# A change to a kernel

A Trainium2 kernel in Tile. Each change is traced through the code before it is run; then its result is given, and at the end why.

## The inputs

From the reference program:

~~~python
D_MODEL = 2048
BATCH = 1
SEQ = 256
DEPTH = 1
RWKV_HEAD_DIM = 64
RWKV_HEADS = (D_MODEL // 2) // RWKV_HEAD_DIM
RWKV_DIM = RWKV_HEADS * RWKV_HEAD_DIM
DECAY_LORA = 64
ICLR_LORA = 64
GATE_LORA = 160
ATTN_HEAD_DIM = 64
ATTN_Q_HEADS = (D_MODEL // 2) // ATTN_HEAD_DIM
ATTN_KV_HEADS = max(1, ATTN_Q_HEADS // 8)
ATTN_GROUP = ATTN_Q_HEADS // ATTN_KV_HEADS
WINDOW = 128
FFN_DIM = 4 * D_MODEL
NORM_EPS = 1e-6
RWKV_GN_EPS = 64e-5
N_BRANCHES = 2
RWKV_COLS = 3 * RWKV_DIM + DECAY_LORA + ICLR_LORA + GATE_LORA
ATTN_Q_COLS = ATTN_Q_HEADS * ATTN_HEAD_DIM
ATTN_KV_COLS = ATTN_KV_HEADS * ATTN_HEAD_DIM
ATTN_COLS = ATTN_Q_COLS + 2 * ATTN_KV_COLS
GATE_COLS = N_BRANCHES * D_MODEL
IN_COLS = RWKV_COLS + ATTN_COLS + GATE_COLS
kernel_name = "hybrid_rwkv7_swa_sink_alibi_block"
_first_inputs = setup_inputs
~~~

The reference program's inputs, by name, type and shape:

~~~text
x: float32 [1, 256, 2048]
c: float32 [1, 2048]
w_ada: float32 [1, 2048, 12288]
b_ada: float32 [1, 12288]
norm1_gain: float32 [1, 2048]
w_in: float32 [1, 2048, 8736]
b_in: float32 [1, 8736]
rwkv_mix: float32 [1, 3360]
rwkv_w0: float32 [1, 1024]
rwkv_w2: float32 [1, 64, 1024]
rwkv_a0: float32 [1, 1024]
rwkv_a2: float32 [1, 64, 1024]
rwkv_g2: float32 [1, 160, 1024]
rwkv_k_k: float32 [1, 1024]
rwkv_k_a: float32 [1, 1024]
rwkv_r_k: float32 [1, 16, 64]
rwkv_ln_w: float32 [1, 1024]
rwkv_ln_b: float32 [1, 1024]
attn_sinks: float32 [1, 16]
w_branch_rwkv: float32 [1, 1024, 2048]
w_branch_attn: float32 [1, 1024, 2048]
w_out: float32 [1, 2048, 2048]
norm2_gain: float32 [1, 2048]
w_up: float32 [1, 2048, 8192]
w_down: float32 [1, 8192, 2048]
final_gain: float32 [2048]
~~~

## The kernel

This version passes the check below. Parts that the changes do not touch are left out, as marked.

~~~python
import math
from contextlib import ExitStack
import numpy as np
import concourse.bass as bass
import concourse.tile as tile
from concourse import mybir
from concourse._compat import with_exitstack
F32 = mybir.dt.float32
F32R = mybir.dt.float32r
AF = mybir.ActivationFunctionType
ALU = mybir.AluOpType
AX = mybir.AxisListType
PSUM = bass.MemoryType.PSUM
P = 128
T = 256
D = 2048
KC = D // P
C = 1024
FFN = 4 * D
HQ = 16
WIN = 128
L = 64
RAWB = 3
RATE_BG = 0.55
RATES = [1.0, 1.25, 1.25, 1.8]
NCH = T // L
NORM_EPS = 1e-6
GN_EPS = 64e-5
KAPPA = -math.exp(-0.5)
O_R, O_K, O_V, O_WD, O_GD = 0, 1024, 2048, 3072, 3200
O_Q, O_AK, O_GR, O_GA = 3360, 4384, 4640, 6688
K_ID, K_BO, K_MT, K_B2, K_LV, K_DI, K_RS, K_ON, K_I16 = 0, 128, 256, 384, 386, 450, 834, 1094, 1222
K_N = 1478
def _constants():
    k = np.zeros((P, K_N), np.float32)
    p = np.arange(P)
    k[:, K_ID:K_ID + P] = np.eye(P)
    k[:, K_BO:K_BO + P] = (p[:, None] // L) == (p[None, :] // L)
    s = (p % L)[:, None]
    t = np.arange(L)[None, :]
    k[:, K_MT:K_MT + L] = t > s
    k[:, K_MT + L:K_MT + 2 * L] = t >= s
    k[:, K_B2:K_B2 + 2] = (p[:, None] // L) == np.arange(2)[None, :]
    tt_, ss_ = s, t
    k[:, K_LV:K_LV + L] = (tt_ // 32 == ss_ // 32) & ((tt_ // 16) % 2 == 1) & ((ss_ // 16) % 2 == 0)
    k[:, K_I16:K_I16 + 256] = np.eye(16).reshape(1, -1)
    q = p[:, None]
    j = np.arange(P)[None, :]
    far = np.float32(1e30)
    own = np.where(q >= j, q - j, far)
# ... lines 51 to 53 left out
    k[:, K_DI + P:K_DI + 2 * P] = np.where((dp >= 0) & (dp < WIN), dp, far)
    rs = np.ones((NCH, L + 1), np.float32)
    rs[:, 0] = 0
    k[:, K_RS:K_RS + NCH * (L + 1)] = rs.reshape(1, -1)
    k[:, K_ON:K_ON + P] = 1.0
    return k
@with_exitstack
def hybrid_block(ctx: ExitStack, tc, x, c, w_ada, b_ada, norm1_gain, w_in, b_in, rwkv_mix, rwkv_w0,
                 rwkv_w2, rwkv_a0, rwkv_a2, rwkv_g2, rwkv_k_k, rwkv_k_a, rwkv_r_k, rwkv_ln_w,
                 rwkv_ln_b, attn_sinks, w_branch_rwkv, w_branch_attn, w_out, norm2_gain, w_up,
                 w_down, final_gain, consts, out):
    nc = tc.nc
    V, S, G, TE = nc.vector, nc.scalar, nc.gpsimd, nc.tensor
    const = ctx.enter_context(tc.tile_pool(name="const", bufs=1))
    wp = ctx.enter_context(tc.tile_pool(name="wp", bufs=2))
    hp = ctx.enter_context(tc.tile_pool(name="hp", bufs=1))
    mm = ctx.enter_context(tc.tile_pool(name="mm", bufs=3, space=PSUM))
    gv = ctx.enter_context(tc.tile_pool(name="gv", bufs=1, space=PSUM))
    ax = ctx.enter_context(tc.tile_pool(name="ax", bufs=4, space=PSUM))
    uid = [0]
    def nm(s):
        uid[0] += 1
        return f"{s}_{uid[0]}"
    def ps_mm():
        return mm.tile([P, 512], F32, tag="mm", name=nm("mm"))
    def ps_ax():
        return ax.tile([P, 512], F32, tag="ax", name=nm("ax"))
    kt = const.tile([P, K_N], F32, name="kt")
    nc.sync.dma_start(kt[:], consts)
    ident = kt[:, K_ID:K_ID + P]
    bones = kt[:, K_BO:K_BO + P]
    ones = kt[:, K_ON:K_ON + P]
    colA = const.tile([P, P], F32, name="colA")
    colB = const.tile([P, 72], F32, name="colB")
    colC = const.tile([P, 96], F32, name="colC")
    cpad = const.tile([P, KC, 32], F32, name="cpad")
    omm = const.tile([P, 27], F32, name="omm")
    bom = const.tile([P, 27], F32, name="bom")
    sc1 = const.tile([P, KC], F32, name="sc1")
    sh1 = const.tile([P, KC], F32, name="sh1")
    sc2 = const.tile([P, KC], F32, name="sc2")
    sh2 = const.tile([P, KC], F32, name="sh2")
    gtc = const.tile([P, 2 * KC], F32, name="gtc")
    kam = const.tile([P, 8], F32, name="kam")
    sinkb = const.tile([P, HQ], F32, name="sinkb")
    A_BR, A_BL, A_BQ, A_BK, A_BG, A_MX, A_ML, A_G1, A_C = 0, 24, 27, 35, 37, 69, 93, 96, 112
    B_W0, B_A0, B_KK, B_KA, B_RK, B_LW, B_LB, B_G2 = 0, 8, 16, 24, 32, 40, 48, 56
    st_ctx = ExitStack()
    st = st_ctx.enter_context(tc.tile_pool(name="st", bufs=1, reuse_waits="tile"))
    rowA = st.tile([P, P], F32, name="rowA")
    rowB = st.tile([P, P], F32, name="rowB")
    rowC = st.tile([96, P], F32, name="rowC")
    G.memset(rowA[:], 0.0)
    G.memset(cpad[:], 0.0)
    def rows(dst, r0, src, n):
        nc.sync.dma_start(dst[r0:r0 + n, :], src.rearrange("(a b) -> a b", b=P))
    rows(rowA, A_C, c, 16)
    rows(rowA, A_G1, norm1_gain, 16)
    xt = st.tile([P, 2, D], F32, name="xt")
    for tb in range(2):
        nc.sync.dma_start(xt[:, tb, :], x[tb * P:(tb + 1) * P, :])
    rows(rowC, 0, b_ada, 96)
    rows(rowA, A_BR, b_in[0:3328], 26)
    nc.sync.dma_start(rowA[26:27, 0:32], b_in[3328:3360].rearrange("(a b) -> a b", a=1))
    rows(rowA, A_BQ, b_in[O_Q:O_Q + 42 * P], 42)
    rows(rowA, A_MX, rwkv_mix[0:3328], 26)
    nc.sync.dma_start(rowA[95:96, 0:32], rwkv_mix[3328:3360].rearrange("(a b) -> a b", a=1))
    for r0, src, n in ((B_W0, rwkv_w0, 8), (B_A0, rwkv_a0, 8), (B_KK, rwkv_k_k, 8),
                       (B_KA, rwkv_k_a, 8), (B_RK, rwkv_r_k, 8), (B_LW, rwkv_ln_w, 8),
                       (B_LB, rwkv_ln_b, 8), (B_G2, norm2_gain, 16)):
        rows(rowB, r0, src, n)
    nc.sync.dma_start(sinkb[:], attn_sinks.rearrange("(a b) -> a b", a=1).broadcast_to([P, HQ]))
    for row, colt, n in ((rowA, colA, P), (rowC, colC, 96), (rowB, colB, 72)):
        pa = ps_ax()
        TE.transpose(pa[:, 0:n], row[0:n, :], kt[0:n, K_ID:K_ID + n])
        V.tensor_copy(colt[:], pa[:, 0:n])
    S.activation(cpad[:, :, 0], colA[:, A_C:A_C + KC], AF.Sigmoid)
    V.tensor_tensor(cpad[:, :, 0], cpad[:, :, 0], colA[:, A_C:A_C + KC], op=ALU.mult)
    V.tensor_scalar(kam[:], colB[:, B_KA:B_KA + 8], -1.0, 1.0, op0=ALU.mult, op1=ALU.add)
    V.tensor_scalar(omm[:], colA[:, A_MX:A_MX + 27], -1.0, 1.0, op0=ALU.mult, op1=ALU.add)
    V.tensor_tensor(bom[:], omm[:], colA[:, 0:27], op=ALU.mult)
    def ada_part(seg, part, dst, gain=None, pool=None):
        col0 = seg * D + part * 512
        pg = gv.tile([P, 512], F32, tag="gv", name=nm("gv"))
        for q in range(4):
            if pool is None:
                t = wp.tile([P, 4, 512], F32, tag="raw", bufs=RAWB, name=nm("ada"))
            else:
                t = pool.tile([P, 4, 512], F32, tag="ada", bufs=4, name=nm("ada"))
            nc.sync.dma_start(t[:], w_ada[q * 512:(q + 1) * 512, col0:col0 + 512]
                              .rearrange("(a p) n -> p a n", p=P))
            for a in range(4):
                TE.matmul(pg[32 * a:32 * a + 32, :], lhsT=cpad[:, 4 * q + a, :], rhs=t[:, a, :],
                          start=(q == 0), stop=(q == 3))
            yield
        acc = wp.tile([P, 512], F32, tag="acc", bufs=1, name=nm("acc"))
        S.copy(acc[:], pg[:])
        ps = ps_ax()
        for j in range(4):
            TE.matmul(ps[:, j:j + 1], lhsT=acc[:, j * P:(j + 1) * P], rhs=ones[:, 0:1], start=True, stop=True)
        o = dst[:, 4 * part:4 * part + 4]
        k0 = seg * KC + 4 * part
        V.tensor_tensor(o, ps[:, 0:4], colC[:, k0:k0 + 4], op=ALU.add)
        if gain is not None:
            V.scalar_tensor_tensor(o, in0=o, scalar=1.0, in1=gain[:, 4 * part:4 * part + 4],
                                   op0=ALU.add, op1=ALU.mult)
    def ada_vec(seg, dst, gain=None):
        for part in range(4):
            yield from ada_part(seg, part, dst, gain)
    def drain(g):
        for _ in g:
            pass
    def rows_of(dst, wide, cols):
        V.tensor_copy(wide[:], cols.unsqueeze(2).broadcast_to([P, KC, P]))
        for j in range(4):
            ps = ps_ax()
            for i in range(4):
                TE.matmul(ps[:, i * P:(i + 1) * P], lhsT=wide[:, 4 * j + i, :], rhs=ident, start=True, stop=True)
            S.copy(dst[:, j * 512:(j + 1) * 512], ps[:])
    bg, side = [], []
    rate = {"bg": 0.0, "side": 0.0}
    owed = {"bg": 0.0, "side": 0.0}
    def advance(queue):
        while queue:
            try:
                next(queue[0])
                return
            except StopIteration:
                queue.pop(0)
    def pulse():
        for n, queue in (("bg", bg), ("side", side)):
            owed[n] += rate[n]
            while owed[n] >= 1.0:
                owed[n] -= 1.0
                advance(queue)
    def finish(queue):
        while queue:
            advance(queue)
    def split(raw, n, width):
        step = max(1, 1024 // width)
        for a in range(0, n, step):
            m = min(step, n - a)
            hi = wp.tile([P, m, width], F32R, tag="whi", bufs=4, name=nm("whi"))
            lo = wp.tile([P, m, width], F32R, tag="wlo", bufs=4, name=nm("wlo"))
            S.copy(hi[:], raw[:, a:a + m, :])
            V.tensor_tensor(lo[:], raw[:, a:a + m, :], hi[:].bitcast(F32), op=ALU.subtract)
            yield a, m, hi, lo
    def feed(ps, w, kblocks, k0, nk, c0, widths, xh, xl):
        width = sum(widths)
        raw = wp.tile([P, nk, width], F32, tag="raw", bufs=RAWB, name=nm("raw"))
        nc.sync.dma_start(raw[:], w.rearrange("(kc p) n -> p kc n", p=P)[:, k0:k0 + nk, c0:c0 + width])
        for a, n, hi, lo in split(raw, nk, width):
            for kk in range(n):
                k = k0 + a + kk
                o = 0
                for j, m in enumerate(widths):
                    for i, (wt, xx) in enumerate(((hi, xh), (hi, xl), (lo, xh))):
                        TE.matmul(ps[0:m, j * T:(j + 1) * T], lhsT=wt[:, kk, o:o + m], rhs=xx[:, k, :],
                                  start=(k == 0 and i == 0 and j == 0), stop=(k == kblocks - 1 and i == 2),
                                  skip_group_check=True)
                    o += m
        pulse()
    def cols_product(w, kblocks, c0, widths, xh, xl):
        ps = ps_mm()
        for k0 in range(0, kblocks, 8):
            feed(ps, w, kblocks, k0, 8, c0, widths, xh, xl)
        return ps
    def rows_product(w, kb0, kblocks, c0, uh, ul):
        pss = [ps_mm(), ps_ax()]
        wv = w.rearrange("(kc p) n -> p kc n", p=P)
        for k0 in range(0, kblocks, 4):
            raw = wp.tile([P, 4, 512], F32, tag="raw", bufs=RAWB, name=nm("raw"))
            nc.sync.dma_start(raw[:], wv[:, kb0 + k0:kb0 + k0 + 4, c0:c0 + 512])
            for a, n, hi, lo in split(raw, 4, 512):
                for kk in range(n):
                    k = k0 + a + kk
                    for tb in range(2):
                        sl = slice(tb * P, (tb + 1) * P)
                        for i, (uu, wt) in enumerate(((uh, hi), (uh, lo), (ul, hi))):
                            TE.matmul(pss[tb][:], lhsT=uu[:, k, sl], rhs=wt[:, kk, :],
                                      start=(k == 0 and i == 0), stop=(k == kblocks - 1 and i == 2))
            pulse()
        return pss
    st_s = st.tile([P, 8], F32, name="st_s")
    sq = st.tile([P, D], F32, name="sq")
    xnT = st.tile([P, KC, T], F32, name="xnT")
    def rstd_of(dst, ss, n, eps):
        V.tensor_scalar(dst, ss, 1.0 / n, eps, op0=ALU.mult, op1=ALU.add)
        S.activation(dst, dst, AF.Sqrt)
        V.reciprocal(dst, dst)
    for tb in range(2):
        S.activation(sq[:], xt[:, tb, :], AF.Square, accum_out=st_s[:, tb:tb + 1])
    rstd_of(st_s[:, 2:4], st_s[:, 0:2], D, NORM_EPS)
    S.activation(xt[:, 0, :], xt[:, 0, :], AF.Copy, scale=st_s[:, 2:3])
    V.tensor_scalar(xt[:, 1, :], xt[:, 1, :], st_s[:, 3:4], None, op0=ALU.mult)
    for k2 in range(KC // 2):
        ps = ps_ax()
        for i in range(2):
            for tb in range(2):
                k = 2 * k2 + i
                TE.transpose(ps[:, i * T + tb * P:i * T + (tb + 1) * P], xt[:, tb, k * P:(k + 1) * P], ident)
        S.copy(xnT[:, 2 * k2:2 * k2 + 2, :].rearrange("p a b -> p (a b)"), ps[:])
    hA = hp.tile([P, KC, T], F32R, tag="hA", name="h_hi")
    hB = hp.tile([P, KC, T], F32R, tag="hB", name="h_lo")
    first = [(O_WD, ps_mm), (O_AK, ps_mm), (O_Q, ps_mm), (O_Q + 256, ps_ax), (O_Q + 512, ps_ax), (O_Q + 768, ps_ax)]
    early = {}
    for part in range(4):
        drain(ada_part(1, part, sc1, colA[:, A_G1:A_G1 + KC], st))
        drain(ada_part(0, part, sh1, None, st))
        for k in range(4 * part, 4 * part + 4):
            V.tensor_scalar(xnT[:, k, :], xnT[:, k, :], sc1[:, k:k + 1], sh1[:, k:k + 1],
                            op0=ALU.mult, op1=ALU.add)
            S.copy(hA[:, k, :], xnT[:, k, :])
            V.tensor_tensor(hB[:, k, :], xnT[:, k, :], hA[:, k, :].bitcast(F32), op=ALU.subtract)
        for c0, mk in first:
            if part == 0:
                early[c0] = mk()
            feed(early[c0], w_in, KC, 4 * part, 4, c0, [P, P], hA, hB)
    st_ctx.close()
    mx_ctx = ExitStack()
    mx = mx_ctx.enter_context(tc.tile_pool(name="mx", bufs=1, reuse_waits="tile"))
    def shifted(dst, ps, m, j):
        mix, om = colA[0:m, A_MX + j:A_MX + j + 1], omm[0:m, j:j + 1]
        S.activation(dst[:, 1:T], ps[:, 1:T], AF.Identity, bias=colA[0:m, j:j + 1], scale=om)
        S.activation(dst[:, 0:1], ps[:, 0:1], AF.Identity, bias=bom[0:m, j:j + 1], scale=om)
        V.scalar_tensor_tensor(dst[:, 1:T], in0=ps[:, 0:T - 1], scalar=mix, in1=dst[:, 1:T],
                               op0=ALU.mult, op1=ALU.add)
    tw = mx.tile([P, T], F32, name="tw")
    sgd = mx.tile([P, T], F32, name="sgd")
    sgd2 = mx.tile([32, T], F32, name="sgd2")
    ps = early[O_WD]
    shifted(tw, ps[:, 0:T], P, 24)
    S.activation(tw[0:L, :], tw[0:L, :], AF.Tanh)
    shifted(sgd, ps[:, T:2 * T], P, 25)
    S.activation(sgd[:], sgd[:], AF.Sigmoid)
    def tl(tag, shape=(T,), bufs=1, dt=F32):
        return mx.tile([P] + list(shape), dt, tag=tag, bufs=bufs, name=nm(tag))
    sgx = tl("sgx", (NCH, L + 1))
    G.memset(sgx[:, :, 0:1], 0.0)
    sbd = [[tl(f"sbd{i}{j}", (P,)) for j in range(2)] for i in range(2)]
    for i in range(2):
        for j in range(2):
            G.memset(sbd[i][j][:], 0.0)
    HS = [slice(0, L), slice(L, 2 * L)]
    def c4(t):
        return t.rearrange("p (c t) -> p c t", c=NCH)
    def chunk(c):
        return slice(c * L, (c + 1) * L)
    def rwkv(ss, inp):
        ar = tl("ar", (2, NCH, 2, L))
        tt = tl("tt", (8, 2, P))
        tok = {n: tl(n, (2, 2, P)) for n in ("vt", "bt", "kt")}
        gT = tl("gT", (2, T))
        bv = tl("bv", (2, T))
        g4 = tl("g4", (2, 8))
        scr = tc.dram_tile([2, 8, L, L], F32, name=nm("scr"))
        for i in range(2):
            b = 2 * ss + i
            rT, kT, vT = inp["r", i], inp["k", i], inp["v", i]
            def col(o):
                return colB[:, o + b:o + b + 1]
            lw = tl("lw", (3, P))
            cl = slice(b * P, (b + 1) * P)
            nc.sync.dma_start(lw[0:L, 0, :], rwkv_w2[:, cl])
            nc.sync.dma_start(lw[L:P, 0, :], rwkv_a2[:, cl])
            nc.sync.dma_start(lw[:, 1, :], rwkv_g2[0:P, cl])
            nc.sync.dma_start(lw[0:32, 2, :], rwkv_g2[P:P + 32, cl])
            p1 = ps_ax()
            TE.matmul(p1[:, 0:T], lhsT=lw[0:L, 0, :], rhs=tw[0:L, :], start=True, stop=True)
            p2 = ps_ax()
            TE.matmul(p2[:, 0:T], lhsT=lw[L:P, 0, :], rhs=tw[L:P, :], start=True, stop=True)
            p3 = ps_ax()
            TE.matmul(p3[:, 0:T], lhsT=lw[:, 1, :], rhs=sgd[:], start=True, stop=False)
            TE.matmul(p3[:, 0:T], lhsT=lw[0:32, 2, :], rhs=sgd2[:], start=False, stop=True)
            S.activation(sgx[:, :, 1:], c4(p1[:, 0:T]), AF.Sigmoid, bias=col(B_W0), scale=1.0)
            aT = tl("aT")
            S.activation(aT[:], p2[:, 0:T], AF.Sigmoid, bias=col(B_A0), scale=1.0)
            S.copy(gT[:, i, :], p3[:, 0:T])
            cs = tl("cs", (NCH, L + 1))
            V.tensor_tensor_scan(cs[:].rearrange("p c t -> p (c t)"), data0=kt[:, K_RS:K_RS + NCH * (L + 1)],
                                 data1=sgx[:].rearrange("p c t -> p (c t)"), initial=0.0, op0=ALU.mult, op1=ALU.add)
            gi = g4[:, i, :]
            V.tensor_copy(gi[:, 0:NCH], cs[:, :, 32])
            V.tensor_tensor(cs[:], cs[:], gi[:, 0:NCH].unsqueeze(2).broadcast_to([P, NCH, L + 1]), op=ALU.subtract)
            eP = tl("eP", (NCH, L + 1))
            S.activation(eP[:], cs[:], AF.Exp, scale=KAPPA)
            eN = tl("eN")
            S.activation(c4(eN[:]), cs[:, :, 1:], AF.Exp, scale=-KAPPA)
            V.tensor_tensor(gi[:, 4:7], cs[:, 0:3, L], gi[:, 1:4], op=ALU.add)
            S.activation(gi[:, 4:7], gi[:, 4:7], AF.Exp, scale=KAPPA)
            kk = tl("kk")
            S.activation(kk[:], kT[:], AF.Square, scale=col(B_KK))
            pn = ps_ax()
            for tb in range(2):
                TE.matmul(pn[:, 2 * tb:2 * tb + 2], lhsT=kk[:, tb * P:(tb + 1) * P], rhs=kt[:, K_B2:K_B2 + 2],
# ... lines 349 to 398 left out
        vt, bt, ktk = tok["vt"], tok["bt"], tok["kt"]
# ... lines 400 to 431 left out
        W = tl("W", (8, L))
# ... lines 433 to 445 left out
        W = tl("W", (8, L))
# ... lines 447 to 460 left out
        for c in range(NCH):
            cp, p = c // 2, c % 2
            R = HS[p]
# ... lines 464 to 507 left out
        for i in range(2):
# ... lines 509 to 531 left out
            V.tensor_tensor(yrl[:, b, :], yo[:], yrh[:, b, :].bitcast(F32), op=ALU.subtract)
    def keyed(ss):
        got = {}
        for name, off, a_b in (("k", O_K, 8), ("r", O_R, 0), ("v", O_V, 16)):
            ps = cols_product(w_in, KC, off + ss * 256, [P, P], hA, hB)
            for i in range(2):
                b = 2 * ss + i
                t = tl(f"in_{name}{i}")
                shifted(t, ps[:, i * T:(i + 1) * T], P, a_b + b)
                got[name, i] = t
        side.append(rwkv(ss, got))
    W3 = 3 * P
    def attention(qb, qT, sT):
        kv = (2 * qb) // 8
        m = tl("m", (20,), 4)
        for hh in range(2):
            hs = slice(hh * L, (hh + 1) * L)
            ps = ps_ax()
            TE.matmul(ps[:, 0:P], lhsT=qT[hs, 0:P], rhs=kd[hs, kv, 0:P], start=True, stop=True)
            TE.matmul(ps[:, P:W3], lhsT=qT[hs, P:T], rhs=kd[hs, kv, :], start=True, stop=True)
            V.scalar_tensor_tensor(sT[:, hh, :], in0=kt[:, K_DI:K_DI + W3],
                                   scalar=-(2.0 ** (-(2 * qb + hh + 1) / 2.0)), in1=ps[:, 0:W3],
                                   op0=ALU.mult, op1=ALU.add)
        yield
        V.tensor_reduce(m[:, 0:2], sT[:, :, 0:P], axis=AX.X, op=ALU.max)
        V.tensor_reduce(m[:, 2:4], sT[:, :, P:W3], axis=AX.X, op=ALU.max)
        sk = sinkb[:, 2 * qb:2 * qb + 2].rearrange("p (o h) -> p o h", o=1).broadcast_to([P, 2, 2])
        def m2(i):
            return m[:, 4 * i:4 * i + 4].rearrange("p (o h) -> p o h", o=2)
        V.tensor_tensor(m2(0), m2(0), sk, op=ALU.max)
        V.tensor_scalar(m[:, 4:8], m[:, 0:4], -1.0, None, op0=ALU.mult)
        V.tensor_tensor(m2(2), sk, m2(0), op=ALU.subtract)
        S.activation(m[:, 8:12], m[:, 8:12], AF.Exp)
        for n in range(2):
            for hh in range(2):
                o = sT[:, hh, 0:P] if n == 0 else sT[:, hh, P:W3]
                i = 2 * n + hh
                S.activation(o, o, AF.Exp, bias=m[:, 4 + i:5 + i], scale=1.0, accum_out=m[:, 12 + i:13 + i])
        V.tensor_tensor(m[:, 12:16], m[:, 12:16], m[:, 8:12], op=ALU.add)
        V.reciprocal(m[:, 16:20], m[:, 12:16])
        for n in range(2):
            for hh in range(2):
                o = sT[:, hh, 0:P] if n == 0 else sT[:, hh, P:W3]
                i = 16 + 2 * n + hh
                V.tensor_scalar(o, o, m[:, i:i + 1], None, op0=ALU.mult)
        yield
        po = ps_ax()
        pTs = tl("dd", (2, W3))
        for hh in range(2):
            pt = ps_ax()
            for kb in range(3):
                TE.transpose(pt[:, kb * P:(kb + 1) * P], sT[:, hh, kb * P:(kb + 1) * P], ident)
            pT = pTs[:, hh, :]
            S.copy(pT, pt[:, 0:W3])
            hs = slice(hh * L, (hh + 1) * L)
            vs = slice(kv * L, (kv + 1) * L)
            TE.matmul(po[hs, 0:P], lhsT=vtok[:, 0, vs], rhs=pT[:, 0:P], start=True, stop=True)
            for kb in range(2):
                TE.matmul(po[hs, P:T], lhsT=vtok[:, kb, vs], rhs=pT[:, (1 + kb) * P:(2 + kb) * P],
                          start=(kb == 0), stop=(kb == 1))
        S.copy(yh[:, qb, :], po[:, 0:T])
        V.tensor_tensor(yl[:, qb, :], po[:, 0:T], yh[:, qb, :].bitcast(F32), op=ALU.subtract)
    def zipped(gens):
        gens = list(gens)
        while gens:
            for g in list(gens):
                try:
                    next(g)
                except StopIteration:
                    gens.remove(g)
            yield
    yh = tl("yh", (8, T), dt=F32R)
    yl = tl("yl", (8, T), dt=F32R)
    kd = tl("vt", (2, T))
    kvf = tl("bt", (2, T))
    vtok = tl("kt", (2, P))
    ps = early[O_AK]
    for i in range(2):
        S.activation(kvf[:, i, :], ps[:, i * T:(i + 1) * T], AF.Identity, bias=colA[:, A_BK + i:A_BK + i + 1], scale=1.0)
    for kv in range(2):
        for hh in range(2):
            G.tensor_copy(kd[HS[hh], kv, :], kvf[HS[kv], 0, :])
    ps = ps_ax()
    for kb in range(2):
        TE.transpose(ps[:, kb * P:(kb + 1) * P], kvf[:, 1, kb * P:(kb + 1) * P], ident)
    S.copy(vtok[:].rearrange("p a b -> p (a b)"), ps[:, 0:2 * P])
    for q2 in range(4):
        ps = early[O_Q + q2 * 256]
        qT = tl(("gT", "bv")[q2 % 2], (2, T))
        for i in range(2):
            bq = A_BQ + 2 * q2 + i
            V.tensor_scalar(qT[:, i, :], ps[:, i * T:(i + 1) * T], colA[:, bq:bq + 1], 0.125,
                            op0=ALU.add, op1=ALU.mult)
        def pair(q2=q2, qT=qT):
            sT = tl("tt", (2, 2, W3))
            yield from zipped([attention(2 * q2 + i, qT[:, i], sT[:, i]) for i in range(2)])
        side.append(pair())
    bg.append(ada_vec(2, gtc[:, 0:KC]))
    bg.append(ada_vec(4, sc2, colB[:, B_G2:B_G2 + KC]))
    bg.append(ada_vec(3, sh2))
    ma = tl("ma", (KC, T))
    def flat(t, g=0):
        return t[:, 2 * g:2 * g + 2, :].rearrange("p a b -> p (a b)")
    def gate(o_g, a_b, g):
        ps = cols_product(w_in, KC, o_g + g * 256, [P, P], hA, hB)
        t = tl("gr", (2, T), 8)
        for i in range(2):
            bc = a_b + 2 * g + i
            S.activation(t[:, i, :], ps[:, i * T:(i + 1) * T], AF.Sigmoid, bias=colA[:, bc:bc + 1], scale=1.0)
        return t
    rate["bg"] = RATE_BG
    rate["side"] = RATES[0]
    ps = cols_product(w_in, KC, O_WD + 256, [32], hA, hB)
    shifted(sgd2, ps[0:32, 0:T], 32, 26)
    S.activation(sgd2[:], sgd2[:], AF.Sigmoid)
    keyed(0)
    gas = [gate(O_GA, A_BG + 16, g) for g in range(4)]
    for g in range(8):
        ps = cols_product(w_branch_attn, 8, g * 256, [P, P], yh, yl)
        if g < 4:
            V.tensor_tensor(flat(ma, g), ps[:], flat(gas[g]), op=ALU.mult)
        else:
            S.copy(flat(ma, g), ps[:])
    yrh = tl("yh", (8, T), dt=F32R)
    yrl = tl("yl", (8, T), dt=F32R)
    rate["side"] = RATES[1]
    keyed(1)
    for g in range(4, 8):
        t = gate(O_GA, A_BG + 16, g)
        V.tensor_tensor(flat(ma, g), flat(ma, g), flat(t), op=ALU.mult)
    keyed(2)
    rate["side"] = RATES[2]
    grs = [gate(O_GR, A_BG, g) for g in range(4)]
    keyed(3)
    rate["side"] = RATES[3]
    grs += [gate(O_GR, A_BG, g) for g in range(4, 8)]
    print("side left", len(side))
    finish(side)
    mhi = hp.tile([P, KC, T], F32R, tag="hA", name="m_hi")
    mlo = hp.tile([P, KC, T], F32R, tag="hB", name="m_lo")
    for g in range(8):
        ps = cols_product(w_branch_rwkv, 8, g * 256, [P, P], yrh, yrl)
        o = flat(grs[g])
        V.tensor_tensor(o, ps[:], o, op=ALU.mult)
        V.tensor_tensor(o, o, flat(ma, g), op=ALU.add)
        S.copy(flat(mhi, g), o)
        V.tensor_tensor(flat(mlo, g), o, flat(mhi, g).bitcast(F32), op=ALU.subtract)
    mx_ctx.close()
    ml = ctx.enter_context(tc.tile_pool(name="ml", bufs=1, reuse_waits="tile"))
    x1 = ml.tile([P, 2, D], F32, name="x1")
    for tb in range(2):
        nc.sync.dma_start(x1[:, tb, :], x[tb * P:(tb + 1) * P, :])
    acc = ml.tile([P, 2, D], F32, name="accd")
    x1T = ml.tile([P, KC, T], F32, tag="ug", bufs=2, name="x1T")
    wide = ml.tile([P, KC, P], F32, tag="fg", name="wide1")
    gt1 = ml.tile([P, D], F32, tag="gt", name="gt1")
    rows_of(gt1, wide, gtc[:, 0:KC])
    ss2 = ml.tile([P, 16], F32, name="ss2")
    for cg in range(4):
        pss = rows_product(w_out, 0, KC, cg * 512, mhi, mlo)
        print('bg left', len(bg)) if cg == 3 else None
        cs_ = slice(cg * 512, (cg + 1) * 512)
        for tb in range(2):
            t = ml.tile([P, 512], F32, tag="tt", bufs=2, name=nm("tt"))
            V.tensor_tensor(t[:], pss[tb][:], gt1[:, cs_], op=ALU.mult)
            V.tensor_tensor(x1[:, tb, cs_], x1[:, tb, cs_], t[:], op=ALU.add)
            S.activation(t[:], x1[:, tb, cs_], AF.Square, accum_out=ss2[:, tb * 4 + cg:tb * 4 + cg + 1])
        for k2 in range(2):
            ps = ps_ax()
            for i in range(2):
                k = cg * 4 + k2 * 2 + i
                for tb in range(2):
                    TE.transpose(ps[:, i * T + tb * P:i * T + (tb + 1) * P], x1[:, tb, k * P:(k + 1) * P], ident)
            k = cg * 4 + k2 * 2
            S.copy(x1T[:, k:k + 2, :].rearrange("p a b -> p (a b)"), ps[:])
    finish(bg)
    V.tensor_reduce(ss2[:, 8:10], ss2[:, 0:8].rearrange("p (a b) -> p a b", a=2), axis=AX.X, op=ALU.add)
    rstd_of(ss2[:, 10:12], ss2[:, 8:10], D, NORM_EPS)
    rb = ml.tile([P, 2, P], F32, name="rb")
    S.copy(rb[:], ss2[:, 10:12].unsqueeze(2).broadcast_to([P, 2, P]))
    ps = ps_ax()
    for tb in range(2):
        TE.matmul(ps[:, tb * P:(tb + 1) * P], lhsT=rb[:, tb, :], rhs=ident, start=True, stop=True)
    rbc = ml.tile([P, T], F32, name="rbc")
    S.copy(rbc[:], ps[:, 0:T])
    hA = hp.tile([P, KC, T], F32R, tag="hA", name="h2_hi")
    hB = hp.tile([P, KC, T], F32R, tag="hB", name="h2_lo")
    for k in range(KC):
        V.scalar_tensor_tensor(x1T[:, k, :], in0=x1T[:, k, :], scalar=sc2[:, k:k + 1], in1=rbc[:],
                               op0=ALU.mult, op1=ALU.mult)
        S.activation(hA[:, k, :], x1T[:, k, :], AF.Identity, bias=sh2[:, k:k + 1], scale=1.0)
        V.scalar_tensor_tensor(hB[:, k, :], in0=x1T[:, k, :], scalar=sh2[:, k:k + 1],
                               in1=hA[:, k, :].bitcast(F32), op0=ALU.add, op1=ALU.subtract)
    bg.append(ada_vec(5, gtc[:, KC:]))
    rate['bg'] = 0.4
    NG = 8
    def up(g):
        u = ml.tile([P, 2, 8, T], F32R, tag="ug", bufs=2, name=nm("u"))
        for c2 in range(4):
            ps = cols_product(w_up, KC, g * 1024 + c2 * 256, [P, P], hA, hB)
            t = ml.tile([P, 512], F32, tag="tt", bufs=2, name=nm("tt"))
            uh = u[:, 0, 2 * c2:2 * c2 + 2, :].rearrange("p a b -> p (a b)")
            ul = u[:, 1, 2 * c2:2 * c2 + 2, :].rearrange("p a b -> p (a b)")
            S.activation(t[:], ps[:], AF.Relu)
            V.tensor_tensor(t[:], t[:], t[:], op=ALU.mult)
            S.copy(uh, t[:])
            V.tensor_tensor(ul, t[:], uh.bitcast(F32), op=ALU.subtract)
        return u
    def down(g, u):
        for cg in range(4):
            cs_ = slice(cg * 512, (cg + 1) * 512)
            pss = rows_product(w_down, g * 8, 8, cg * 512, u[:, 0], u[:, 1])
            for tb in range(2):
# ... lines 745 to 748 left out
                if g == NG - 1:
# ... lines 750 to 752 left out
                    t = ml.tile([P, 512], F32, tag="tt", bufs=2, name=nm("tt"))
# ... lines 754 to 756 left out
    for g in range(NG):
        nxt = up(g + 1) if g + 1 < NG else None
        if g == NG - 2:
            finish(bg)
            wide = ml.tile([P, KC, P], F32, tag="fg", name="wide2")
            gt2 = ml.tile([P, D], F32, tag="gt", name="gt2")
            rows_of(gt2, wide, gtc[:, KC:])
            fg = ml.tile([P, D], F32, tag="fg", name="fg")
# ... lines 765 to 769 left out
    for tb in range(2):
# ... lines 771 to 777 left out
_INS = ['x', 'c', 'w_ada', 'b_ada', 'norm1_gain', 'w_in', 'b_in', 'rwkv_mix', 'rwkv_w0', 'rwkv_w2',
# ... lines 779 to 781 left out
def kernel(**inputs):
# ... lines 783 to 786 left out
    for name in _INS:
# ... lines 788 to 794 left out
        args.append(nc.dram_tensor(f"in_{name}_dram", a.shape, mybir.dt.from_np(a.dtype), kind="ExternalInput").ap())
    k = _constants()
    arrays["consts_dram"] = k
    args.append(nc.dram_tensor("consts_dram", k.shape, F32, kind="ExternalInput").ap())
    args.append(nc.dram_tensor("out_0_dram", (T, D), F32, kind="ExternalOutput").ap())
# ... lines 800 to 804 left out
~~~

## The check

Each version is built for the chip and then run in the instruction-level simulator with its race detector on. The run must end, and the outputs must be finite and agree with the reference within bounds. A version can fail by a data race, a semaphore race, a deadlock, NaN or inf, wrong values, a read of memory that it has not written, or a refusal by the build. The simulator fills memory that was never written with NaN and refuses most reads of bytes that still belong to an earlier tile. Tile gives a tile its slot at its first write; tiles of one tag take their slots in the order in which the code first writes them, while other ready work may be reordered; a deadlock over slots is found when the kernel is built. The race detector takes semaphore waits and drains, with what follows from them, as order. Queue order serves between TensorE's matmuls and transposes, except in the row-tile case below; on another engine it does not order a compute instruction's write after an earlier compute instruction's read, whatever the distance. It also counts as data races, when nothing orders them, two engines on one PSUM bank and 32-partition quadrant, reads included; two matmuls from different row tiles of one tiling mode into one bank and quadrant; and two Pool instructions in which different Q7 cores both read or both write the same 16 partitions, the cores being counted from each operand's start partition. A wait on an engine's compute instruction covers its earlier compute instructions. Most reads of SBUF or PSUM bytes last written under another tensor's name are refused, padding included.

## Change 1, to the kernel above

~~~diff
--- before.py
+++ after.py
@@ -21,7 +21,9 @@
 WIN = 128
 L = 64
 RAWB = 3
-RATE_BG = 0.55
+RATE_BG = 0.6
+RATE_ADA = 1.0
+NGA = 8
 RATES = [1.0, 1.25, 1.25, 1.8]
 NCH = T // L
 NORM_EPS = 1e-6
@@ -67,8 +69,7 @@
     const = ctx.enter_context(tc.tile_pool(name="const", bufs=1))
     wp = ctx.enter_context(tc.tile_pool(name="wp", bufs=2))
     hp = ctx.enter_context(tc.tile_pool(name="hp", bufs=1))
-    mm = ctx.enter_context(tc.tile_pool(name="mm", bufs=3, space=PSUM))
-    gv = ctx.enter_context(tc.tile_pool(name="gv", bufs=1, space=PSUM))
+    mm = ctx.enter_context(tc.tile_pool(name="mm", bufs=4, space=PSUM))
     ax = ctx.enter_context(tc.tile_pool(name="ax", bufs=4, space=PSUM))
     uid = [0]
     def nm(s):
@@ -98,20 +99,22 @@
     sinkb = const.tile([P, HQ], F32, name="sinkb")
     A_BR, A_BL, A_BQ, A_BK, A_BG, A_MX, A_ML, A_G1, A_C = 0, 24, 27, 35, 37, 69, 93, 96, 112
     B_W0, B_A0, B_KK, B_KA, B_RK, B_LW, B_LB, B_G2 = 0, 8, 16, 24, 32, 40, 48, 56
-    st_ctx = ExitStack()
-    st = st_ctx.enter_context(tc.tile_pool(name="st", bufs=1, reuse_waits="tile"))
-    rowA = st.tile([P, P], F32, name="rowA")
-    rowB = st.tile([P, P], F32, name="rowB")
-    rowC = st.tile([96, P], F32, name="rowC")
+    mx_ctx = ExitStack()
+    mx = mx_ctx.enter_context(tc.tile_pool(name="mx", bufs=1, reuse_waits="tile"))
+    def tl(tag, shape=(T,), bufs=1, dt=F32):
+        return mx.tile([P] + list(shape), dt, tag=tag, bufs=bufs, name=nm(tag))
+    rowA = tl("vt", (P,))
+    rowB = tl("bt", (P,))
+    rowC = tl("kt", (P,))
     G.memset(rowA[:], 0.0)
     G.memset(cpad[:], 0.0)
     def rows(dst, r0, src, n):
         nc.sync.dma_start(dst[r0:r0 + n, :], src.rearrange("(a b) -> a b", b=P))
     rows(rowA, A_C, c, 16)
     rows(rowA, A_G1, norm1_gain, 16)
-    xt = st.tile([P, 2, D], F32, name="xt")
+    xt = [tl(n, (D,)) for n in ("yh", "yl")]
     for tb in range(2):
-        nc.sync.dma_start(xt[:, tb, :], x[tb * P:(tb + 1) * P, :])
+        nc.sync.dma_start(xt[tb][:], x[tb * P:(tb + 1) * P, :])
     rows(rowC, 0, b_ada, 96)
     rows(rowA, A_BR, b_in[0:3328], 26)
     nc.sync.dma_start(rowA[26:27, 0:32], b_in[3328:3360].rearrange("(a b) -> a b", a=1))
@@ -132,34 +135,46 @@
     V.tensor_scalar(kam[:], colB[:, B_KA:B_KA + 8], -1.0, 1.0, op0=ALU.mult, op1=ALU.add)
     V.tensor_scalar(omm[:], colA[:, A_MX:A_MX + 27], -1.0, 1.0, op0=ALU.mult, op1=ALU.add)
     V.tensor_tensor(bom[:], omm[:], colA[:, 0:27], op=ALU.mult)
-    def ada_part(seg, part, dst, gain=None, pool=None):
-        col0 = seg * D + part * 512
-        pg = gv.tile([P, 512], F32, tag="gv", name=nm("gv"))
+    def ada_sum(acc, n, dst, c0, seg, gain):
+        ps = ps_ax()
+        for j in range(n):
+            TE.matmul(ps[:, j:j + 1], lhsT=acc[:, j * P:(j + 1) * P], rhs=ones[:, 0:1], start=True, stop=True)
+        o = dst[:, c0:c0 + n]
+        V.tensor_tensor(o, ps[:, 0:n], colC[:, seg * KC + c0:seg * KC + c0 + n], op=ALU.add)
+        if gain is not None:
+            V.scalar_tensor_tensor(o, in0=o, scalar=1.0, in1=gain[:, c0:c0 + n], op0=ALU.add, op1=ALU.mult)
+    def ada_tile(seg, part, q):
+        t = wp.tile([P, 4, 512], F32, tag="raw", bufs=RAWB, name=nm("ada"))
+        nc.sync.dma_start(t[:], w_ada[q * 512:(q + 1) * 512, seg * D + part * 512:seg * D + (part + 1) * 512]
+                          .rearrange("(a p) n -> p a n", p=P))
+        return t
+    def ada_pe(seg, part, dst, gain):
+        pg = ps_ax()
         for q in range(4):
-            if pool is None:
-                t = wp.tile([P, 4, 512], F32, tag="raw", bufs=RAWB, name=nm("ada"))
-            else:
-                t = pool.tile([P, 4, 512], F32, tag="ada", bufs=4, name=nm("ada"))
-            nc.sync.dma_start(t[:], w_ada[q * 512:(q + 1) * 512, col0:col0 + 512]
-                              .rearrange("(a p) n -> p a n", p=P))
+            t = ada_tile(seg, part, q)
             for a in range(4):
                 TE.matmul(pg[32 * a:32 * a + 32, :], lhsT=cpad[:, 4 * q + a, :], rhs=t[:, a, :],
                           start=(q == 0), stop=(q == 3))
             yield
-        acc = wp.tile([P, 512], F32, tag="acc", bufs=1, name=nm("acc"))
+        acc = wp.tile([P, 512], F32, tag="acc", bufs=2, name=nm("acc"))
         S.copy(acc[:], pg[:])
-        ps = ps_ax()
-        for j in range(4):
-            TE.matmul(ps[:, j:j + 1], lhsT=acc[:, j * P:(j + 1) * P], rhs=ones[:, 0:1], start=True, stop=True)
-        o = dst[:, 4 * part:4 * part + 4]
-        k0 = seg * KC + 4 * part
-        V.tensor_tensor(o, ps[:, 0:4], colC[:, k0:k0 + 4], op=ALU.add)
-        if gain is not None:
-            V.scalar_tensor_tensor(o, in0=o, scalar=1.0, in1=gain[:, 4 * part:4 * part + 4],
-                                   op0=ALU.add, op1=ALU.mult)
+        ada_sum(acc, 4, dst, 4 * part, seg, gain)
+    def ada_dve(seg, part, dst, gain):
+        acc = wp.tile([P, 512], F32, tag="acc", bufs=2, name=nm("acc"))
+        for q in range(4):
+            t = ada_tile(seg, part, q)
+            for a in range(4):
+                ck = cpad[:, 4 * q + a, 0:1]
+                if q == 0 and a == 0:
+                    V.tensor_scalar(acc[:], t[:, a, :], ck, None, op0=ALU.mult)
+                else:
+                    V.scalar_tensor_tensor(acc[:], in0=t[:, a, :], scalar=ck, in1=acc[:],
+                                           op0=ALU.mult, op1=ALU.add)
+            yield
+        ada_sum(acc, 4, dst, 4 * part, seg, gain)
     def ada_vec(seg, dst, gain=None):
         for part in range(4):
-            yield from ada_part(seg, part, dst, gain)
+            yield from ada_dve(seg, part, dst, gain)
     def drain(g):
         for _ in g:
             pass
@@ -198,25 +213,25 @@
             S.copy(hi[:], raw[:, a:a + m, :])
             V.tensor_tensor(lo[:], raw[:, a:a + m, :], hi[:].bitcast(F32), op=ALU.subtract)
             yield a, m, hi, lo
-    def feed(ps, w, kblocks, k0, nk, c0, widths, xh, xl):
-        width = sum(widths)
+    def feed(w, k0, nk, c0, blocks, xh, xl, begin, end):
+        width = sum(m for _, _, m in blocks)
         raw = wp.tile([P, nk, width], F32, tag="raw", bufs=RAWB, name=nm("raw"))
         nc.sync.dma_start(raw[:], w.rearrange("(kc p) n -> p kc n", p=P)[:, k0:k0 + nk, c0:c0 + width])
         for a, n, hi, lo in split(raw, nk, width):
             for kk in range(n):
                 k = k0 + a + kk
                 o = 0
-                for j, m in enumerate(widths):
+                for ps, j, m in blocks:
                     for i, (wt, xx) in enumerate(((hi, xh), (hi, xl), (lo, xh))):
                         TE.matmul(ps[0:m, j * T:(j + 1) * T], lhsT=wt[:, kk, o:o + m], rhs=xx[:, k, :],
-                                  start=(k == 0 and i == 0 and j == 0), stop=(k == kblocks - 1 and i == 2),
+                                  start=(k == begin and i == 0 and j == 0), stop=(k == end and i == 2),
                                   skip_group_check=True)
                     o += m
         pulse()
     def cols_product(w, kblocks, c0, widths, xh, xl):
         ps = ps_mm()
         for k0 in range(0, kblocks, 8):
-            feed(ps, w, kblocks, k0, 8, c0, widths, xh, xl)
+            feed(w, k0, 8, c0, [(ps, j, m) for j, m in enumerate(widths)], xh, xl, 0, kblocks - 1)
         return ps
     def rows_product(w, kb0, kblocks, c0, uh, ul):
         pss = [ps_mm(), ps_ax()]
@@ -234,44 +249,68 @@
                                       start=(k == 0 and i == 0), stop=(k == kblocks - 1 and i == 2))
             pulse()
         return pss
-    st_s = st.tile([P, 8], F32, name="st_s")
-    sq = st.tile([P, D], F32, name="sq")
-    xnT = st.tile([P, KC, T], F32, name="xnT")
+    st_s = tl("m", (20,), 4)
+    sq = tl("tt", (D,))
+    xnT = [tl("gr", (2, T), 8) for _ in range(KC // 2)]
     def rstd_of(dst, ss, n, eps):
         V.tensor_scalar(dst, ss, 1.0 / n, eps, op0=ALU.mult, op1=ALU.add)
         S.activation(dst, dst, AF.Sqrt)
         V.reciprocal(dst, dst)
     for tb in range(2):
-        S.activation(sq[:], xt[:, tb, :], AF.Square, accum_out=st_s[:, tb:tb + 1])
+        S.activation(sq[:], xt[tb][:], AF.Square, accum_out=st_s[:, tb:tb + 1])
     rstd_of(st_s[:, 2:4], st_s[:, 0:2], D, NORM_EPS)
-    S.activation(xt[:, 0, :], xt[:, 0, :], AF.Copy, scale=st_s[:, 2:3])
-    V.tensor_scalar(xt[:, 1, :], xt[:, 1, :], st_s[:, 3:4], None, op0=ALU.mult)
+    S.activation(xt[0][:], xt[0][:], AF.Copy, scale=st_s[:, 2:3])
+    V.tensor_scalar(xt[1][:], xt[1][:], st_s[:, 3:4], None, op0=ALU.mult)
     for k2 in range(KC // 2):
         ps = ps_ax()
         for i in range(2):
             for tb in range(2):
                 k = 2 * k2 + i
-                TE.transpose(ps[:, i * T + tb * P:i * T + (tb + 1) * P], xt[:, tb, k * P:(k + 1) * P], ident)
-        S.copy(xnT[:, 2 * k2:2 * k2 + 2, :].rearrange("p a b -> p (a b)"), ps[:])
+                TE.transpose(ps[:, i * T + tb * P:i * T + (tb + 1) * P], xt[tb][:, k * P:(k + 1) * P], ident)
+        S.copy(xnT[k2][:].rearrange("p a b -> p (a b)"), ps[:])
     hA = hp.tile([P, KC, T], F32R, tag="hA", name="h_hi")
     hB = hp.tile([P, KC, T], F32R, tag="hB", name="h_lo")
-    first = [(O_WD, ps_mm), (O_AK, ps_mm), (O_Q, ps_mm), (O_Q + 256, ps_ax), (O_Q + 512, ps_ax), (O_Q + 768, ps_ax)]
-    early = {}
+    ma = tl("ma", (KC, T))
+    def flat(t, g=0):
+        return t[:, 2 * g:2 * g + 2, :].rearrange("p a b -> p (a b)")
+    def modulated(part):
+        gemv = ada_pe if part == 0 else ada_dve
+        yield from gemv(1, part, sc1, colA[:, A_G1:A_G1 + KC])
+        yield from gemv(0, part, sh1, None)
+        for k in range(4 * part, 4 * part + 4):
+            t = xnT[k // 2][:, k % 2, :]
+            V.tensor_scalar(t, t, sc1[:, k:k + 1], sh1[:, k:k + 1], op0=ALU.mult, op1=ALU.add)
+            S.copy(hA[:, k, :], t)
+            V.tensor_tensor(hB[:, k, :], t, hA[:, k, :].bitcast(F32), op=ALU.subtract)
+    e_l, e_k = ps_mm(), ps_mm()
+    e_q = [ps_mm(), ps_ax(), ps_ax(), ps_ax()]
+    drain(modulated(0))
     for part in range(4):
-        drain(ada_part(1, part, sc1, colA[:, A_G1:A_G1 + KC], st))
-        drain(ada_part(0, part, sh1, None, st))
-        for k in range(4 * part, 4 * part + 4):
-            V.tensor_scalar(xnT[:, k, :], xnT[:, k, :], sc1[:, k:k + 1], sh1[:, k:k + 1],
-                            op0=ALU.mult, op1=ALU.add)
-            S.copy(hA[:, k, :], xnT[:, k, :])
-            V.tensor_tensor(hB[:, k, :], xnT[:, k, :], hA[:, k, :].bitcast(F32), op=ALU.subtract)
-        for c0, mk in first:
-            if part == 0:
-                early[c0] = mk()
-            feed(early[c0], w_in, KC, 4 * part, 4, c0, [P, P], hA, hB)
-    st_ctx.close()
-    mx_ctx = ExitStack()
-    mx = mx_ctx.enter_context(tc.tile_pool(name="mx", bufs=1, reuse_waits="tile"))
+        k0 = 4 * part
+        if part < 3:
+            bg.append(modulated(part + 1))
+            rate["bg"] = RATE_ADA
+        feed(w_in, k0, 4, O_WD, [(e_l, 0, P), (e_l, 1, P)], hA, hB, 0, KC - 1)
+        feed(w_in, k0, 4, O_AK, [(e_k, 0, P), (e_k, 1, P)], hA, hB, 0, KC - 1)
+        for q in range(2):
+            feed(w_in, k0, 4, O_Q + 512 * q, [(e_q[2 * q + a], j, P) for a in range(2) for j in range(2)],
+                 hA, hB, 0, KC - 1)
+        for g in range(0, NGA, 2):
+            ps = [ps_mm(), ps_ax()]
+            feed(w_in, k0, 4, O_GA + 256 * g, [(ps[a], j, P) for a in range(2) for j in range(2)],
+                 hA, hB, k0, k0 + 3)
+            for a in range(2):
+                o = flat(ma, g + a)
+                if part == 0:
+                    S.copy(o, ps[a][:])
+                else:
+                    V.tensor_tensor(o, ps[a][:], o, op=ALU.add)
+                if part == 3:
+                    for j in range(2):
+                        bc = A_BG + 16 + 2 * (g + a) + j
+                        o = ma[:, 2 * (g + a) + j, :]
+                        S.activation(o, o, AF.Sigmoid, bias=colA[:, bc:bc + 1], scale=1.0)
+        finish(bg)
     def shifted(dst, ps, m, j):
         mix, om = colA[0:m, A_MX + j:A_MX + j + 1], omm[0:m, j:j + 1]
         S.activation(dst[:, 1:T], ps[:, 1:T], AF.Identity, bias=colA[0:m, j:j + 1], scale=om)
@@ -281,13 +320,11 @@
     tw = mx.tile([P, T], F32, name="tw")
     sgd = mx.tile([P, T], F32, name="sgd")
     sgd2 = mx.tile([32, T], F32, name="sgd2")
-    ps = early[O_WD]
+    ps = e_l
     shifted(tw, ps[:, 0:T], P, 24)
     S.activation(tw[0:L, :], tw[0:L, :], AF.Tanh)
     shifted(sgd, ps[:, T:2 * T], P, 25)
     S.activation(sgd[:], sgd[:], AF.Sigmoid)
-    def tl(tag, shape=(T,), bufs=1, dt=F32):
-        return mx.tile([P] + list(shape), dt, tag=tag, bufs=bufs, name=nm(tag))
     sgx = tl("sgx", (NCH, L + 1))
     G.memset(sgx[:, :, 0:1], 0.0)
     sbd = [[tl(f"sbd{i}{j}", (P,)) for j in range(2)] for i in range(2)]
@@ -605,7 +642,7 @@
     kd = tl("vt", (2, T))
     kvf = tl("bt", (2, T))
     vtok = tl("kt", (2, P))
-    ps = early[O_AK]
+    ps = e_k
     for i in range(2):
         S.activation(kvf[:, i, :], ps[:, i * T:(i + 1) * T], AF.Identity, bias=colA[:, A_BK + i:A_BK + i + 1], scale=1.0)
     for kv in range(2):
@@ -616,7 +653,7 @@
         TE.transpose(ps[:, kb * P:(kb + 1) * P], kvf[:, 1, kb * P:(kb + 1) * P], ident)
     S.copy(vtok[:].rearrange("p a b -> p (a b)"), ps[:, 0:2 * P])
     for q2 in range(4):
-        ps = early[O_Q + q2 * 256]
+        ps = e_q[q2]
         qT = tl(("gT", "bv")[q2 % 2], (2, T))
         for i in range(2):
             bq = A_BQ + 2 * q2 + i
@@ -629,9 +666,6 @@
     bg.append(ada_vec(2, gtc[:, 0:KC]))
     bg.append(ada_vec(4, sc2, colB[:, B_G2:B_G2 + KC]))
     bg.append(ada_vec(3, sh2))
-    ma = tl("ma", (KC, T))
-    def flat(t, g=0):
-        return t[:, 2 * g:2 * g + 2, :].rearrange("p a b -> p (a b)")
     def gate(o_g, a_b, g):
         ps = cols_product(w_in, KC, o_g + g * 256, [P, P], hA, hB)
         t = tl("gr", (2, T), 8)
@@ -645,23 +679,20 @@
     shifted(sgd2, ps[0:32, 0:T], 32, 26)
     S.activation(sgd2[:], sgd2[:], AF.Sigmoid)
     keyed(0)
-    gas = [gate(O_GA, A_BG + 16, g) for g in range(4)]
+    for g in range(NGA, 8):
+        t = gate(O_GA, A_BG + 16, g)
+        G.tensor_copy(flat(ma, g), flat(t))
     for g in range(8):
         ps = cols_product(w_branch_attn, 8, g * 256, [P, P], yh, yl)
-        if g < 4:
-            V.tensor_tensor(flat(ma, g), ps[:], flat(gas[g]), op=ALU.mult)
-        else:
-            S.copy(flat(ma, g), ps[:])
+        V.tensor_tensor(flat(ma, g), ps[:], flat(ma, g), op=ALU.mult)
     yrh = tl("yh", (8, T), dt=F32R)
     yrl = tl("yl", (8, T), dt=F32R)
     rate["side"] = RATES[1]
     keyed(1)
-    for g in range(4, 8):
-        t = gate(O_GA, A_BG + 16, g)
-        V.tensor_tensor(flat(ma, g), flat(ma, g), flat(t), op=ALU.mult)
+    grs = [gate(O_GR, A_BG, g) for g in range(2)]
     keyed(2)
     rate["side"] = RATES[2]
-    grs = [gate(O_GR, A_BG, g) for g in range(4)]
+    grs += [gate(O_GR, A_BG, g) for g in range(2, 4)]
     keyed(3)
     rate["side"] = RATES[3]
     grs += [gate(O_GR, A_BG, g) for g in range(4, 8)]
~~~

### Trace

1. Hunks in order.
 - Constants: `RATE_BG` goes to 0.6; `RATE_ADA` and `NGA = 8` are new.
 - PSUM pools: `gv` (1 bank) is dropped and `mm` has 4, with `ax` still 4.
 - Pool `st` is removed. `mx` and `tl` move up; row tiles take tags `vt`, `bt`, `kt`; `xt` takes `yh`, `yl`.
 - `ada_part` becomes `ada_sum`, `ada_tile`, `ada_pe` and `ada_dve`; `acc` goes to bufs=2.
 - `feed` takes blocks `(ps, j, m)` and `begin`/`end`.
 - `st_s`, `sq`, `xnT` take tags `m`, `tt`, `gr`. The part loop gains background `modulated` and all eight attention-gate products into `ma`.
 - `early[...]` becomes `e_l`, `e_k`, `e_q`; the later `ma` and `flat` are removed.
 - Main sequence: `gas` disappears, the gate loop is `range(NGA, 8)`, the branch product multiplies by `ma`, and `grs` gates are redistributed.

2. PSUM count. 4 + 4 = 8 banks, and the Trainium skill's PSUM page gives 8 per partition. In the part loop `e_l`, `e_k`, `e_q[0]` hold three `mm`, `e_q[1..3]` hold three `ax`, and each gate pair takes the fourth of each. It fits exactly.

3. Can `ada_sum` deadlock on the last `ax` slot? With rate 1.0, feeds 1 to 4 of a part bring `modulated` to its fourth yield. The pulse in feed 5 (gate g=0) runs `ada_sum`, whose tile needs the slot that `ps[1]` holds. `ps[1]` is released by `S.copy(o, ps[a][:])` or the add into `ma`, which needs only finished matmuls and `ma`. Neither depends on `ada_sum`, and ready work may pass a blocked write. The chain is `ps[1]` of g=0, then the sum, then `ps[1]` of g=2: no cycle.

4. Accumulation flags. `start=(k == begin and i == 0 and j == 0)` fires once per bank, since every block list has one j=0 per tile. Its j=1 half starts on cleared bits and overwrites. For gates at part 3, begin=12 and end=15, and k runs 12..15. For `e_q`, begin=0 and end=15 across four parts. `ada_sum` tiles live in other banks, so no `first_mm` there clears a partial sum. Correct.

5. Columns. `O_Q + 512*q` with `e_q[2*q+a]` gives `e_q[q2]` the columns from `O_Q + 256*q2`. For g=6 the gate read ends at 6688+1536+512 = 8736 = `IN_COLS`. The bias column is `A_BG + 16 + 2*(g+a) + j`, equal to that in `gate`. Width 512 gives `split` step 2, so `whi` stays 4 KiB; raw is 4*512*4 = 8 KiB as before.

6. `ada_dve`. `ck` is `[P, 1]` F32 and the operands are SBUF F32, legal on VectorE. Sixteen products go into `acc`, the first by `tensor_scalar`, so nothing unwritten is read. The ones matmul then sums partitions, as for the PE path. `colC` index `seg*KC + 4*part` matches the old `k0`.

7. Is `hA` ready for each part? `modulated(part+1)` has 8 yields and a part has 1+1+2+4 = 8 feeds. The final piece, which writes `hA` and `hB`, comes in `finish(bg)` at the end of the part, before the next part's feeds. Closed.

8. Shared tags. `rowA` is memset whole, `rowB` is written on 72 rows and read on 72, `rowC` on 96 and 96. `tt` is 2048 elements either way and `gr` has 8 slots for 8 `xnT` tiles. `yh` now holds `xt[0]` first and the attention output later; `yl` likewise holds `xt[1]`. Space: `acc` adds 2 KiB; `mx` cannot be totalled because the rwkv lines are left out.

9. Removed gates also remove pulses, and attention is a generator on `side`. Who guarantees that `yh` and `yl` are complete before `cols_product(w_branch_attn, 8, g * 256, [P, P], yh, yl)`? No `finish(side)` stands before it; only the pulse count does.
 Work needed: each `pair` is `zipped` over two attentions with two yields each. Rounds 1 and 2 end in a yield. In round 3 both generators end, having written `S.copy(yh[:, qb, :], po[:, 0:T])` and the `yl` subtract, and `zipped` yields again. That is three advances per pair; on the fourth call `advance` pops it and starts the next pair at once. Pairs finish at advances 3, 6, 9 and 12.

10. Pulses before the first branch feed. `rate["side"] = RATES[0]` = 1.0 and `owed["side"]` is 0.0, as the side rate was 0 during the part loop.
 Old: the `sgd2` product 2, `keyed(0)` 3 products of 2 = 6, and four `gas` gates of 2 = 8, total 16. Sixteen is at least 12, so all four pairs were traced.
 New: 2 + 6 = 8, and `for g in range(NGA, 8)` is `range(8, 8)`, which adds none. Total 8.
 After 8 advances pairs 0 and 1 are done (qb 0..3), and pair 2 has gone through round 2 only. Blocks 4..7 of `yh` and `yl` have no write in the code yet.

11. The first branch feed. With g=0, `feed(w, 0, 8, ...)` loops k = 0..7 before its single `pulse()` at the end. The matmul `rhs=xx[:, k, :]` at k=4 reads `yh[:, 4, :]`. Pair 2's round 3 is issued only in the pulse after this feed. Tile draws dependencies from accesses already issued, so the later writes become writes after this read, and no wait can bring them forward.
 What lies there: `xt[0]` filled the whole 8 KiB slot, so these bytes were last written under `xt[0]`'s name, and in `yl` under `xt[1]`'s. The simulator refuses such a read.

12. Can anything else advance `side` earlier? The part-loop pulses precede the appends, and the `print`/`finish(side)` line comes after `keyed(3)`. `keyed(0)` appends the rwkv generator behind the pairs. Neither adds an advance. At g=1 pair 2 is complete and pair 3 still is not, so the read is incomplete for several groups.

13. Remaining places. Background: 16 + 1 advances complete `ada_vec(2)`. Before `rows_of(gt1, ...)` there are 2 + 6 + 8 + 18 + 16 + 8 = 58 pulses at 0.6, about 34 advances, so `gtc` is ready. `sc2` and `sh2` follow `finish(bg)`. The `grs` list reaches 2+2+4 = 8 tiles in 8 slots.

14. Weighing. Banks, flags, columns and the new gate arithmetic hold up. The fault is certain on every schedule: the attention branch product is issued after 8 side advances where 12 are needed, so it reads blocks 4..7 of `yh` and `yl` while they still hold the normalised input. The space sum stays open but grew by only 2 KiB. The forecast is a refused read of another tile's bytes.

Verdict before the run: it reads memory that it has not written, or goes out of bounds (chance of passing: 3 in 100).

### Result

The version read memory that it had not written, or went out of bounds.

~~~text
RuntimeError: Attempt to read data for sbuf tensor yh_265_2239 (id: 230) accessed memory that's potentially conflicting with
  - yh_4_95 (line 105, id: 23)
~~~

## Trying a fix

Steps 9 to 11 found this fault: `yh_265_2239` is the attention output and `yh_4_95` is `xt[0]`. This repair must supply twelve side advances from eight pulses. Rate 1.5 does; 1.75 likewise restores 17.5 advances over ten pulses after each rwkv append, where four gate pulses disappeared.

~~~diff
--- before.py
+++ after.py
@@ -25,5 +25,5 @@
 RATE_ADA = 1.0
 NGA = 8
-RATES = [1.0, 1.25, 1.25, 1.8]
+RATES = [1.5, 1.75, 1.75, 1.8]
 NCH = T // L
 NORM_EPS = 1e-6
~~~

Eight pulses at 1.5 give exactly twelve advances, the last before the first branch feed, so all eight blocks of `yh` and `yl` are issued. Eight branch pulses then give rwkv(0) twelve advances before `yrh` is bound, as in the passing kernel. Banks and space do not change. The risk is a new slot order in the left-out rwkv lines, or an error in early tag sharing that the first fault hid. Chance of passing: 83 in 100.

The patched version passed the check.

The run confirms that the eighth pulse now brings the twelfth advance before the first branch feed; it was not run on a chip. The patch cures the fault and keeps the change, giving up the old spacing of attention work. No run tested 1.75 alone, and "after each rwkv append" is false: ten pulses follow only those of `keyed(1)` and `keyed(2)`. Advancing until `len(side)` is 1 before the branch loop would also issue all the attention writes in time. That was not run, and at the old rates it leaves rwkv(0) fewer advances before `keyed(1)`, which the left-out rwkv lines may not allow.

## Why change 1 failed

By the check's rules, most reads of bytes last written under another tile's name are refused, and this matmul's read was. Tile orders conflicting accesses as the code issues them, and only the pulse count put the attention writes before the branch product. The passing kernel's sixteen pulses protected it.

A chip would be harmed (not run): by the code, the first product would take leftover normalised input in blocks 4..7 instead of attention output.

The trace in hindsight. The forecast before the first run was right, and steps 9 to 11 decided it. Recounted: 16 old pulses, 8 new, 58 before `gt1` with 34 background advances, and 8 yields of `modulated` against 8 feeds per part all hold. Step 8 is loose in one detail: "`tt` is 2048 elements either way". `sq` and the rwkv `tt` have 2048, but the pair's `sT` of shape `(2, 2, W3)` has 1536; the slot takes the largest, so it is harmless. Step 8 left the space total open because lines are left out; the failing run got past the build, which settles that and the bank-deadlock question of step 3. The patched version passed, so no second fault showed.

To carry over. When a change removes products that pulse a background queue, recount the advances left before the first consumer of what that queue writes, against the advances its generators need.
